# A change to a kernel

A Trainium2 kernel in Tile. Each change is traced through the code before it is run; then its result is given, and at the end why.

## The inputs

From the reference program:

~~~python
D_MODEL = 1024
BATCH = 1
SEQ = 1024
DEPTH = 2
N_META = 16
CHUNK = 64
N_PAD = (-N_META) % CHUNK
DN_HEADS = 4
DN_HEAD_DIM = 128
DN_WIDTH = DN_HEADS * DN_HEAD_DIM
SC_GROUPS = 4
SC_WIDTH = D_MODEL - DN_WIDTH
MIX_WIDTH = DN_WIDTH + SC_WIDTH
DN_CONV = 3
SC_CONV = 3
D_FF = ((-(-8 * D_MODEL // 3) + 255) // 256) * 256
RMS_EPS = 1e-6
L2_EPS = 1e-6
IN_SIZES = (3 * DN_WIDTH, DN_WIDTH, 2 * DN_HEADS, 2 * DN_HEADS, SC_WIDTH, SC_WIDTH, SC_WIDTH)
IN_WIDTH = 4 * DN_WIDTH + 4 * DN_HEADS + 3 * SC_WIDTH
kernel_name = "hymba_gdn_shortconv_encoder"
_drawn_inputs = setup_inputs
def setup_inputs(seed: int = 0) -> dict:
    key = jax.random.key(seed)
    ks = jax.random.split(key, 16)
    f32 = jnp.float32
    x = jax.random.normal(ks[0], (BATCH, SEQ, D_MODEL), f32)
    meta_tokens = jax.random.normal(ks[1], (N_META, D_MODEL), f32)
    norm1_w = 1.0 + 0.01 * jax.random.normal(ks[2], (DEPTH, D_MODEL), f32)
    w_in = jax.random.normal(ks[3], (DEPTH, D_MODEL, IN_WIDTH), f32) * D_MODEL ** -0.5
    conv_qkv_w = jax.random.normal(ks[4], (DEPTH, DN_CONV, 3 * DN_WIDTH), f32) * DN_CONV ** -0.5
    a_log = jnp.log(jax.random.uniform(ks[5], (DEPTH, 2, DN_HEADS), f32, minval=1.0, maxval=16.0))
    dt = jnp.exp(jax.random.uniform(ks[6], (DEPTH, 2, DN_HEADS), f32,
                                    minval=math.log(1e-3), maxval=math.log(1e-1)))
    dt_bias = dt + jnp.log(-jnp.expm1(-dt))
    dn_norm_w = 1.0 + 0.01 * jax.random.normal(ks[7], (DEPTH, DN_HEAD_DIM), f32)
    sc_conv_w = jax.random.normal(ks[8], (DEPTH, SC_CONV, SC_WIDTH), f32) * SC_CONV ** -0.5
    w_out = jax.random.normal(ks[9], (DEPTH, MIX_WIDTH, D_MODEL), f32) * MIX_WIDTH ** -0.5
    norm2_w = 1.0 + 0.01 * jax.random.normal(ks[10], (DEPTH, D_MODEL), f32)
    w_gate_up = jax.random.normal(ks[11], (DEPTH, D_MODEL, 2 * D_FF), f32) * D_MODEL ** -0.5
    w_down = jax.random.normal(ks[12], (DEPTH, D_FF, D_MODEL), f32) * D_FF ** -0.5
    final_norm_w = 1.0 + 0.01 * jax.random.normal(ks[13], (D_MODEL,), f32)
    return {"x": x, "meta_tokens": meta_tokens, "norm1_w": norm1_w, "w_in": w_in,
            "conv_qkv_w": conv_qkv_w, "a_log": a_log, "dt_bias": dt_bias,
            "dn_norm_w": dn_norm_w, "sc_conv_w": sc_conv_w, "w_out": w_out,
            "norm2_w": norm2_w, "w_gate_up": w_gate_up, "w_down": w_down,
            "final_norm_w": final_norm_w}
def setup_inputs(seed=0):
    import zlib
    import numpy as np
    out = dict(_drawn_inputs(seed))
    spreads = {}
    factors = {'meta_tokens': 2.865,
     'norm1_w': 3.116,
     'dn_norm_w': 8.0,
     'norm2_w': 6.153,
     'final_norm_w': 5.486}
    for name, (base, spread) in spreads.items():
        noise = np.random.default_rng([zlib.crc32(name.encode()), seed]).standard_normal(out[name].shape)
        drawn = base * np.exp(spread * noise) if base else spread * noise
        out[name] = __import__('jax').numpy.asarray(drawn.astype(out[name].dtype))
    for name, factor in factors.items():
        out[name] = (out[name] * factor).astype(out[name].dtype)
    return out
~~~

## The kernel

This version passes the check below. Parts that the changes do not touch are left out, as marked.

~~~python
from contextlib import ExitStack
import concourse.bass as bass
import concourse.tile as tile
from concourse import mybir
from concourse._compat import with_exitstack
F32 = mybir.dt.float32
F32R = mybir.dt.float32r
BF16 = mybir.dt.bfloat16
AF = mybir.ActivationFunctionType
ALU = mybir.AluOpType
DEPTH = 2
D = 1024
KT = 8
NMETA = 16
L = 1040
# ... lines 16 to 32 left out
def trunk(ctx: ExitStack, tc: tile.TileContext, xT, w_in, w_ba, w_out, w_gu, w_dn,
          par_d, alog_d, dtb_d, cst_d, eye_d, out):
    nc = tc.nc
    sb = ctx.enter_context(tc.tile_pool(name="sb", bufs=1))
# ... lines 37 to 49 left out
    def c4k(tag="c"):
        return sb.tile([128, L], F32, tag="c", bufs=2, name=nm(tag))
# ... lines 52 to 62 left out
    def after(ins, prev):
        if prev is not None:
            tc.add_manual_dep(ins.ins, prev.ins.name, dep, reason="order")
        return ins
# ... lines 67 to 70 left out
    tt = nc.vector.tensor_tensor
# ... lines 72 to 85 left out
    jobs, jobs2, jobs3 = [], [], []
# ... lines 87 to 91 left out
            return f()
        here = tc.cur_priority
        at_prio(cell[0])
        r = f()
        cell[0] = tc.cur_priority
        at_prio(here)
        return r
    def wsplit(src, hi, lo, raw=None):
        kk = src.shape[1]
        if raw is None:
            raw = wp.tile([128, WK, 128], F32, tag="raw", bufs=2, name=nm("raw"))
        dma(raw[:, 0:kk, :], src)
        whi_done[0] = hasten(wpr, lambda: act(out=hi, in_=raw[:, 0:kk, :], func=AF.Copy))
        whi_done[1] = hasten(wpr, lambda: tt(out=lo, in0=raw[:, 0:kk, :], in1=hi.bitcast(F32), op=ALU.subtract))
    def wload(src, nk):
        res = []
        step = min(nk, WK)
        for k0 in range(0, nk, step):
            kk = min(step, nk - k0)
            hi = wp.tile([128, WK, 128], F32R, tag="whi", name=nm("whi"))
            lo = wp.tile([128, WK, 128], F32R, tag="wlo", name=nm("wlo"))
            wsplit(src[:, k0:k0 + kk, :], hi[:, 0:kk, :], lo[:, 0:kk, :])
            for k in range(kk):
# ... lines 115 to 121 stand in the diff
            ps = (pool or pacc)()
            K = len(xs)
            here = tc.cur_priority
            if mmp[0] is not None:
                at_prio(mmp[0])
            ks = order if order and n1 == L else range(K)
            for i, k in enumerate(ks):
                (wh, wl), (xh, xl) = ws[k], xs[k]
                mm(ps[:, :n], wh, xh[:, n0:n1], start=(i == 0), stop=False)
                mm(ps[:, :n], wh, xl[:, n0:n1], start=False, stop=False)
                last_mm[0] = mm(ps[:, :n], wl, xh[:, n0:n1], start=False, stop=(i == K - 1))
            ends_.append(last_mm[0])
            if mmp[0] is not None:
                mmp[0] = tc.cur_priority
                at_prio(here)
# ... lines 137 to 143 stand in the diff
            for q in (jobs, jobs2, jobs3):
                f = q.pop(0) if q else None
                if f is not None:
                    f()
    def split_scaled(h, wcol, xh, xl):
        act(out=xh, in_=h, func=AF.Copy, scale=wcol)
        return stt(out=xl, in0=h, scalar=wcol, in1=xh.bitcast(F32), op0=ALU.mult, op1=ALU.subtract)
    def add_sq(h, ss, first, add=nc.vector.tensor_tensor, dve=False, prev=None):
        if first:
            after(act(out=ss, in_=h, func=AF.Square), prev)
        else:
            sq = c4k("sq")[:, 0:h.shape[1]]
            if dve:
                after(tt(out=sq, in0=h, in1=h, op=ALU.mult), prev)
            else:
                after(act(out=sq, in_=h, func=AF.Square), prev)
            add(out=ss, in0=ss, in1=sq, op=ALU.add)
    cols = {}
    def finish_rstd(ss, chunks):
        for j, (n0, n1) in enumerate(chunks):
            n = n1 - n0
            ps = bank("abb"[j])
            mm(ps[:, :n], ones, ss[:, n0:n1], start=True, stop=True)
            act(out=ss[:, n0:n1], in_=ps[:, :n], func=AF.Sqrt, scale=1.0 / D, bias=cols["eps"])
            nc.vector.reciprocal(out=ss[:, n0:n1], in_=ss[:, n0:n1])
    def finish_bc(ss, n0, n1, dst, ps=None, r=None):
        e = (n1 - n0) // 4
        sums = ps is None
        ps = bank("a") if sums else ps
        for j in range(4 if sums else 0):
            mm(ps[32 * j:32 * j + 32, 0:e], ones[:, 0:32], ss[:, n0 + e * j:n0 + e * j + e], start=True, stop=True, skip_group_check=True)
        r = (c4k("r") if r is None else r)[:, 0:e]
        act(out=r, in_=ps[:, 0:e], func=AF.Sqrt, scale=1.0 / D, bias=cols["eps"])
        nc.vector.reciprocal(out=r, in_=r)
        dma(dst[:, 0:e], r.rearrange("(a b) c -> a b c", b=32)[:, 0, :])
        if 4 * e == L:
            dma(ss[:, n0:n1], dst.rearrange("a e -> (a e)").partition_broadcast(128))
        else:
            dma(ss[:, n0:n1].rearrange("p (a e) -> p a e", a=4), dst[:, 0:e].partition_broadcast(128))
    S = [(("a0", "a1", "a2"), "a3"), (("b0", "b1", "b2"), "b3")]
    def new_x(tags):
        (t0, t1, t2), r = tags
        A, B, C = big(t0, F32R), big(t1, F32R), big(t2, F32R)
        R = [row(r, F32R, 3) for _ in range(3)] + [row(r + "f", F32R)]
        return [(A[:, k, :], B[:, k, :]) for k in range(4)] + [(C[:, k, :], R[k]) for k in range(4)]
    x = new_x(S[0])
    h0 = [big(S[1][0][0]), big(S[1][0][1])]
    ss = row("rstd")
# ... lines 192 to 201 left out
    for j, (n0, n1) in enumerate(FULL):
# ... lines 203 to 217 left out
    sqs = [sqs[:, i, :] for i in range(4)] + [c4k("sq") for _ in range(2)]
# ... lines 219 to 223 left out
        return tt(out=sqs[i], in0=hv[m], in1=hv[m], op=ALU.mult)
    def first_sums():
        order = (0, 4, 1, 5, 2, 6, 3, 7)
        for i0 in (0, 2, 4, 6):
            ready = [square(i, order[i]) for i in (i0, i0 + 1)]
            for i in (i0, i0 + 1):
                for j in range(4):
                    one = mm(fps[32 * j:32 * j + 32, 0:260], ones[:, 0:32], sqs[i][:, 260 * j:260 * j + 260], start=(i == 0), stop=(i == KT - 1), skip_group_check=True)
                    if i == i0 and j == 0:
                        after(one, ready[1])
# ... lines 234 to 243 left out
    nc.vector.memset(sel, 0.0)
    nc.vector.memset(sel[:, 3:4], 1.0)
    tt(out=sel2, in0=ident[:, 0:16], in1=ident[:, 32:48], op=ALU.add)
    for j in (2, 3):
        tt(out=sel2, in0=sel2, in1=ident[:, 32 * j:32 * j + 16], op=ALU.add)
    dma(misc, cst_d[:, C_MISC:C_MISC + 1])
    mask16 = misc[:, 0:1]
    cols["eps"] = epsc
    alog = sb.tile([128, 2, 8], F32, name="alog")
    dtb = sb.tile([128, 2, 8], F32, name="dtb")
    dma(alog, alog_d.partition_broadcast(128))
    dma(dtb, dtb_d.partition_broadcast(128))
    hsrc = xT
    for l in range(DEPTH):
        last = l == DEPTH - 1
        X, Y = S[l % 2], S[1 - l % 2]
        pcol = lambda c: par[:, l * P_L + c:l * P_L + c + 1]
        pcol2 = lambda c, n: par[:, l * P_L + c:l * P_L + c + n]
        rstd = ss
        base = tc.cur_priority
        o0 = 16 if last else 0
        ochunks = TAIL if last else FULL
        def inproj(i, evac, pool=None, chunks=FULL, order=None):
            ws = pre.pop(i) if i in pre else wload(w_in[l, i], KT)
# ... lines 268 to 274 stand in the diff
                nc.vector.tensor_copy(t[:, n0:n1], ps)
            return f
        def trow():
            return row(Y[1], F32, 3)
        def conv(src, dst, wc, prev=None):
            after(act(out=dst, in_=src, func=AF.Copy, scale=pcol(wc + 1)), prev)
            stt(out=dst[:, 1:L], in0=src[:, 0:L - 1], scalar=pcol(wc), in1=dst[:, 1:L], op0=ALU.mult, op1=ALU.add)
            stt(out=dst[:, 0:L - 1], in0=src[:, 1:L], scalar=pcol(wc + 2), in1=dst[:, 0:L - 1], op0=ALU.mult, op1=ALU.add)
        szd = dram.tile([4, 128, L], F32, name=nm("szd"))
        yd = dram.tile([4, 128, L], F32, name=nm("yd"))
        vkd = dram.tile([9, 128, 2, 512], F32, name=nm("vkd"))
        aqd = dram.tile([9, 2, 128, 512], F32, name=nm("aqd"))
        gd = dram.tile([72, 128], F32, name=nm("gd"))
        rnd = dram.tile([8, L], F32, name=nm("rnd"))
        od = dram.tile([9, 128, 512], F32, name=nm("od"))
        hd = dram.tile([KT, 128, L], F32, name=nm("hd"))
        m0d = dram.tile([2, 2, 4, 16, 16], F32, name=nm("m0d"))
        rsd = [dram.tile([4, 260], F32, name=nm("rsd")) for _ in range(2)]
        off = sb.tile([128, 2, 128], F32, tag="off", name=nm("off"))
        dma(off.rearrange("p a b -> p (a b)"), cst_d[:, C_NF:C_NF + 256])
        gt = big("P0")
        wr = gt[:, 3, 0:128].rearrange("p (k m) -> p k m", k=8)
        wb = gt[:, 3, 128:384].rearrange("p (k m) -> p k m", k=8)
        bat = gt[:, 0, :]
# ... lines 299 to 310 left out
        def gates():
            tt(out=bat, in0=bat, in1=rstd, op=ALU.mult)
# ... lines 313 to 367 left out
        kq = {"q": big(Y[0][1]), "k": big(Y[0][0])}
        QT, KTt = kq["q"], kq["k"]
        def normalise(dst, l2, r):
# ... lines 371 to 375 left out
            for h in range(H):
                bc = c4k("bc")
                qdma(bc, rnd[r + h].partition_broadcast(128))
                tt(out=dst[:, h, :], in0=dst[:, h, :], in1=bc, op=ALU.mult)
        def k_out(c, prev):
# ... lines 381 to 383 left out
            for h in range(H):
                after(nc.tensor.transpose(ps[:, h * 128:(h + 1) * 128], KTt[:, h, s0:s0 + 128], ident), prev if h == 0 else None)
# ... lines 386 to 405 left out
        Pd, Pv = [], []
# ... lines 407 to 410 left out
        def chunk_g(c):
            if not Pd:
                Pd.extend(sb.tile([128, 4 * L], F32, tag=f"P{d}", name=nm("P")) for d in range(2))
                Pv.extend(p[:, 0:4096].rearrange("p (q i) -> p q i", i=128) for p in Pd)
                p_ = sb.tile([128, 4 * L], F32, tag=Y[0][2], name=nm("ptm"))
                ptm.extend(p_[:, 512 * i:512 * i + 512].rearrange("p (h i) -> p h i", h=4) for i in range(8))
            n, s0 = span(c)
            for d in (dirs0 if c == 0 else (0, 1)):
                gr = ptm[(2 * c + d) % 8]
                adma(gr[0:n, :, 0:n], gd[36 * d + 4 * c:36 * d + 4 * c + 4, 0:n].partition_broadcast(n))
                for h in range(H):
                    stt(out=gr[0:n, h, 0:n], in0=gr[0:n, h, 0:n], scalar=nGb[0:n, d, c, h:h + 1], in1=off[0:n, d, 0:n], op0=ALU.subtract, op1=ALU.add)
                act(out=gr[0:n, :, 0:n], in_=gr[0:n, :, 0:n], func=AF.Exp, scale=-1.0)
                if c > 0 or not last:
                    adma(dtd[c, d].rearrange("p (h i) -> p h i", h=4)[0:n, :, 0:n], gr[0:n, :, 0:n])
        def chunk_p(c):
            n, s0 = span(c)
            kk = bank("b").rearrange("p (h i) -> p h i", h=4)
            for h in range(H):
                end = mm(kk[:, h, 0:n], KTt[:, h, s0:s0 + 128], KTt[:, h, s0:s0 + n], start=True, stop=True)
                if h == 0:
                    after(end, last_mm[0])
            k_out(c, end)
            for d in (dirs0 if c == 0 else (0, 1)):
                gr = ptm[(2 * c + d) % 8]
                P0 = t2k("p0")[0:16, :, 0:16] if c == 0 else None
                dst = P0 if c == 0 else Pv[d][:, 4 * c - 4:4 * c, :]
                tt(out=dst, in0=kk[0:n, :, 0:n], in1=gr[0:n, :, 0:n], op=ALU.mult)
                if c == 0:
                    dma(m0d[d, 0].rearrange("h j i -> j h i"), P0)
                    def meta(d=d):
                        mt = t2k("mt").rearrange("p a b -> p (a b)")[0:4].rearrange("p (w a b) -> p w a b", w=2, a=16)
                        Wm, Zm = mt[:, 0], mt[:, 1]
                        Tm = t2k("mt").rearrange("p a b -> p (a b)")[0:4, 0:256].rearrange("p (a b) -> p a b", a=16)
                        dma(Wm, m0d[d, 0])
                        dma(Zm, eye_d[0:4, :, :][:, 0:16, 0:16])
                        for s in (range(15, 0, -1) if d == 0 else range(0, 15)):
                            r0, r1, a0, a1 = (0, s, s, 16) if d == 0 else (s + 1, 16, 0, s + 1)
                            sh = [4, r1 - r0, a1 - a0]
                            ptt(out=Tm[:, r0:r1, a0:a1], in0=Wm[:, r0:r1, s:s + 1].to_broadcast(sh), in1=Zm[:, s:s + 1, a0:a1].to_broadcast(sh), op=ALU.mult)
                            ptt(out=Zm[:, r0:r1, a0:a1], in0=Zm[:, r0:r1, a0:a1], in1=Tm[:, r0:r1, a0:a1], op=ALU.subtract)
                        dma(m0d[d, 1], Zm)
                        pack(Z0[d][:, 0:16], m0d[d, 1])
                    metas.append(meta)
            if c in (0, 5) and metas:
                metas.pop(0)()
        def chunk_a0():
            qk = bank("b")
            low(lambda: [mm(qk[32 * h:32 * h + 32, 0:16], KTt[:, h, 0:32], QT[:, h, 0:16], start=True, stop=True, skip_group_check=True) for h in range(H)])
            for d in range(2):
                dt_ = t2k("dt")[:, 0, 0:16]
                nc.vector.memset(dt_, 0.0)
                pack(dt_, dtd[0, d].rearrange("p (h i) -> h p i", h=4)[:, 0:16, 0:16])
                tt(out=at0[d][:, 0:16], in0=qk[:, 0:16], in1=dt_, op=ALU.mult)
        def chunk_a(c):
            if c == 0:
                return None if last else chunk_a0()
            n, s0 = span(c)
            qk = bank("b").rearrange("p (h i) -> p h i", h=4)
            low(lambda: [mm(qk[0:n, h, 0:n], KTt[:, h, s0:s0 + n], QT[:, h, s0:s0 + n], start=True, stop=True) for h in range(H)])
            for d in (0, 1):
                dt_ = t2k("dt")
                adma(dt_[0:n, :, 0:n], dtd[c, d].rearrange("p (h i) -> p h i", h=4)[0:n, :, 0:n])
                tt(out=dt_, in0=qk[0:n, :, 0:n], in1=dt_[0:n, :, 0:n], op=ALU.mult)
                dma(aqd[c, d], dt_.rearrange("p a b -> p (a b)"))
        B = [slice(32 * b, 32 * b + 32) for b in range(4)]
        inv = {}
        def sub_start():
            tile_ = big(Y[0][2]).rearrange("p a b -> p (a b)")
            inv["W"], inv["X"] = tile_[:, 0:2048], tile_[:, 2048:4096]
            W, Xi = (inv[n].rearrange("p (d a b) -> p d a b", d=2, a=32) for n in "WX")
            dg = [c4k("x")[:, 0:1024].rearrange("p (a b) -> p a b", a=32) for _ in range(2)]
# ... lines 483 to 489 stand in the diff
            Tm = c4k("Tm")
            for j in range(0, 31):
                sh = [128, 2, 31 - j, j + 1]
                t = Tm[:, 0:2 * sh[2] * sh[3]].rearrange("p (d a b) -> p d a b", d=2, a=sh[2])
                tt(out=t, in0=W[:, :, j + 1:32, j:j + 1].to_broadcast(sh), in1=Xi[:, :, j:j + 1, 0:j + 1].to_broadcast(sh), op=ALU.mult)
                tt(out=Xi[:, :, j + 1:32, 0:j + 1], in0=Xi[:, :, j + 1:32, 0:j + 1], in1=t, op=ALU.subtract)
        def invert():
# ... lines 497 to 505 stand in the diff
            pairs = [(0, 0, 1), (0, 2, 3), (1, 3, 2), (1, 1, 0)]
# ... lines 507 to 517 stand in the diff
            def view(t, c):
                return t.rearrange("p (q c) -> p q c", c=c)
            banks_ = {}
            def first(part):
                if part == 0:
                    banks_["1"] = [view(bank("f"), 32) for _ in halves]
                pss = banks_["1"]
                def turn(q):
                    out = []
                    for i in range(2):
                        out += [mm(pss[i][B[s ^ 2 * i], q, :], Pv[d][B[f], 16 * i + q, B[s]], XB[d][B[f], 16 * i + q, :], **kw) for (d, f, s) in pairs]
                    return out
                low(lambda: [turn(q) for q in range(8 * part, 8 * part + 8)][0][0], True)
                if part == 1:
                    act(out=QS[:, halves[0], :], in_=pss[0], func=AF.Copy, scale=-1.0)
                    act(out=QS[H64[0], halves[1], :], in_=pss[1][H64[1]], func=AF.Copy, scale=-1.0)
                    act(out=QS[H64[1], halves[1], :], in_=pss[1][H64[0]], func=AF.Copy, scale=-1.0)
            def second_third(qs, part):
                if part == 0:
                    banks_["2"] = [view(bank(t), 32) for t in "bf"]
                ps2, ps3 = banks_["2"]
                def turn(q):
                    out = [mm(ps2[B[f], q - qs.start, :], QS[B[s], q, :], Pv[d][B[s], q, B[s]], **kw) for (d, f, s) in pairs]
                    return out + [mm(ps3[B[s], q - qs.start, :], Pv[d][B[s], q, B[s]], QS[B[s], q, :], **kw) for (d, f, s) in (pairs[0], pairs[2])]
                low(lambda: [turn(q) for q in range(qs.start + 8 * part, qs.start + 8 * part + 8)][0][0], True)
                if part == 0:
                    return
                for d, f, s in (pairs[0], pairs[2]):
                    fo = 32 * (f % 2)
                    nc.vector.tensor_copy(XF[B[s], qs, fo:fo + 32], ps3[B[s]])
                for i, (d, f, s) in enumerate(pairs):
                    if i % 2:
                        act(out=Pv[d][B[f], qs, B[s]], in_=ps2[B[f]], func=AF.Copy)
                    else:
                        nc.vector.tensor_copy(Pv[d][B[f], qs, B[s]], ps2[B[f]])
            eights = [slice(8 * i, 8 * i + 8) for i in range(4)]
            def fourth():
                pss = [view(bank("fb"[i % 2]), 64) for i in range(4)]
                def turns(i):
                    out = []
                    for q in range(8):
                        for j in (i, i + 1):
                            for d in range(2):
                                F_, S_ = H64[d], H64[1 - d]
                                out.append(mm(pss[j][S_ if j == i else F_, q, :], Pv[d][F_, 8 * j + q, S_], XF[F_, 8 * j + q, :], **kw))
                    return out
                low(lambda: [turns(i) for i in (0, 2)][0][0], True)
                for j in range(4):
                    if j % 2 == 0:
                        act(out=XS[:, eights[j], :], in_=pss[j], func=AF.Copy, scale=-1.0)
                    else:
                        act(out=XS[H64[0], eights[j], :], in_=pss[j][H64[1]], func=AF.Copy, scale=-1.0)
                        ts(out=XS[H64[1], eights[j], :], in0=pss[j][H64[0]], scalar1=-1.0, scalar2=None, op0=ALU.mult)
            def fifth():
                pss = [view(bank("fb"[i % 2]), 64) for i in range(4)]
                def turns(i):
                    out = []
                    for q in range(8):
                        for j in (i, i + 1):
                            for d in range(2):
                                F_, S_ = H64[d], H64[1 - d]
                                out.append(mm(pss[j][F_ if j == i else S_, q, :], XS[S_, 8 * j + q, :], Pv[d][S_, 8 * j + q, S_], **kw))
                    return out
                low(lambda: [turns(i) for i in (0, 2)][0][0], True)
                for j in range(4):
                    for d in range(2):
                        F_, S_ = H64[d], H64[1 - d]
                        to, ps = Pv[d][F_, eights[j], S_], pss[j][F_ if j % 2 == 0 else S_]
                        if d == 0:
# ... lines 587 to 593 stand in the diff
            if which not in l2s:
                l2s[which] = bank("f")
            for j, (n0, n1) in enumerate([(260 * j, 260 * j + 260) for j in range(4)]):
                one = mm(l2s[which][32 * j:32 * j + 32, :n1 - n0], sel[:, 3 - q:35 - q], sq_[:, n0:n1], start=(q == 0), stop=(q == 3), skip_group_check=True)
                if j == 0:
                    after(one, last_mm[0])
            if q == 3 and which == "k":
                normalise(KTt, l2s["k"], 4)
            elif q == 3:
                query_lengths(l2s["q"])
        def query_lengths(l2):
            r4 = t2k("r4").rearrange("p a b -> p (a b)")[:, 0:260]
            nc.vector.tensor_copy(r4, l2[:, 0:260])
            for h in range(H):
                qdma(rnd[h].rearrange("(a c) -> a c", a=4), r4.rearrange("(a b) c -> a b c", b=32)[:, h, :])
            rows = t2k("rows").rearrange("p a b -> p (a b)")[:, 0:128]
            nc.gpsimd.memset(rows, 0.0)
            for h in range(H):
                qdma(rows[9 * h:9 * h + 1, 0:16], rnd[h:h + 1, 0:16])
                qdma(rows[9 * h + 1:9 * h + 9, :], rnd[h, 16:L].rearrange("(c p) -> c p", p=128))
            def turn():
                ps = pa()
                low(lambda: nc.tensor.transpose(ps[:, 0:128], rows, ident))
                ts(out=g[:, 0].rearrange("p c h -> p h c"), in0=ps[:, 0:36].rearrange("p (h c) -> p h c", h=4), scalar1=HD * EPS, scalar2=HD * EPS * EPS, op0=ALU.mult, op1=ALU.add)
                if not last:
                    m0_col(2, g[:, 0, 0, :])
            jobs.append(turn)
        def lengths(which, q, row_, buf):
            act(out=row_, in_=row_, func=AF.Silu)
            act(out=buf, in_=row_, func=AF.Square)
            jobs.append(lambda: sums(which, q, buf))
# ... lines 625 to 629 left out
        if l == 0:
            opened = [trow(), trow()]
            ws = [pre.pop(4), pre.pop(5)]
            for n0n1 in FULL:
                for t, w, pool in zip(opened, ws, (None, lambda: bank("f"))):
                    dense(w, x, [n0n1], to_row_late(t), pool)
                    if n0n1[1] == L and pool is None:
                        first_sums()
                        gate_rows()
        for pos, i in enumerate(seq):
            hh = pos % 4
            if pos == 2:
                evp[0] = base - 60000
            lov[0] = pos > 3
            late = pos < (2, 1)[l]
            if pos < len(opened):
                t = opened[pos]
            else:
                t = trow()
                inproj(i, to_row_late(t) if late else to_row(t))
            if late:
                tt(out=t, in0=t, in1=rstd, op=ALU.mult)
            dst = (QT if i < 4 else KTt)[:, hh, :]
# ... lines 653 to 673 stand in the diff
        def z_tile(m):
            t = trow()
            inproj(12 + m, to_row(t), chunks=ochunks)
            t = t[:, o0:L]
            act(out=t, in_=t, func=AF.Silu)
            ts(out=t, in0=t, scalar1=pcol(P_DN), scalar2=None, op0=ALU.mult)
            dma(szd[m][:, o0:L], t)
        def low(f, hold=False):
            here = tc.cur_priority
            at_prio(mmp[0])
            one = f()
            if hold:
                after(one, last_mm[0])
            mmp[0] = tc.cur_priority
            at_prio(here)
        def v_store(i, v, c0):
            ps = pa()
            if c0 == 0:
                low(lambda: nc.tensor.transpose(ps[:, 0:128], v[:, 0:128], ident))
                vm = t2k("vm")[0:32, 0, :]
                here = tc.cur_priority
                at_prio(evp[0])
                nc.vector.tensor_copy(vm, ps[0:32, 0:128])
                evp[0] = tc.cur_priority
                at_prio(here)
                dma(vkd[0, 0:32, 0, i * 128:(i + 1) * 128], vm)
            else:
                vt = v[:, 16 + 128 * (c0 - 1):16 + 128 * (c0 + 3)]
                for c in range(4):
                    low(lambda: nc.tensor.transpose(ps[:, c * 128:(c + 1) * 128], vt[:, 128 * c:128 * c + 128], ident))
                act(out=vt, in_=ps, func=AF.Copy)
                adma(vkd[c0:c0 + 4, :, 0, i * 128:(i + 1) * 128].rearrange("c p e -> p c e"), vt.rearrange("p (c e) -> p c e", c=4))
        ca = [0, 1, 8, 2, 7, 3, 6, 4, 5]
        for i in range(4):
            t = trow()
            inproj(8 + i, to_row(t))
            v = trow() if i % 2 == 0 else row(Y[1] + "f")
            conv(t, v, P_CV + 3 * (8 + i))
            act(out=v, in_=v, func=AF.Silu)
            jobs.extend([lambda i=i, v=v, c0=c0: v_store(i, v, c0) for c0 in (0, 1, 5)])
        def sc_tile(i):
            t0 = trow()
            inproj(16 + 3 * i, to_row(t0))
# ... lines 717 to 723 stand in the diff
            conv(t0, t2, P_SC + 3 * i)
            if i < 3:
                t1 = trow()
                inproj(18 + 3 * i, to_row(t1), chunks=ochunks)
                tt(out=t2[:, o0:L], in0=t2[:, o0:L], in1=t1[:, o0:L], op=ALU.mult)
                dma(yd[i][:, o0:L], t2[:, o0:L])
            else:
                tt(out=t2, in0=t2, in1=rstd, op=ALU.mult)
                inproj(18 + 3 * i, times(t2), chunks=ochunks, order=(4, 5, 6, 7, 0, 1, 2, 3))
            return t2
        y3 = None
        for j, q in enumerate((4, 5, 0, 6, 7, 1, 2, 3)):
            lov[0] = j < 2
# ... lines 737 to 743 stand in the diff
                z_tile(q - 4)
        mmp[0] = None
        evp[0] = None
        assert not (jobs or jobs2 or jobs3)
        top = tc.cur_priority
        rec = sb.tile([128, 4 * L], F32, tag=Y[0][2], name=nm("rec"))
        O = QT
        St = [t2k("S") for _ in range(2)]
        qso = [t2k("qs") for _ in range(2)]
        vvs = [c4k("vv") for _ in range(2)]
        bk = [[bank("f"), bank("f")], [bank("b"), bank("b")]]
        fin = row(Y[1] + "f")
        nfin = [0]
        done = set()
        read = {}
        def v4(t, p=128):
            return t[0:p].rearrange("p (h e) -> p h e", h=4)
        ready, ends = [{}, {}], [None, None]
        def scan_step(d, c, first, final, tied=False, behind=None):
            n, s0 = 128, 16 + 128 * (c - 1)
            base = d * 2048
            V, K, A, sz = (rec[:, base + 512 * i:base + 512 * i + 512].rearrange("p (h e) -> p h e", h=4) for i in range(4))
            dma(V[0:n].rearrange("p h e -> p (h e)"), vkd[c, 0:n, 0, :])
# ... lines 767 to 769 left out
            Zs = [Pv[d][:, (c - 1) * 4 + h, :] for h in range(4)]
# ... lines 771 to 775 left out
            def gm(*args, **kw):
                one = mm(*args, **kw)
                if opened[0] is not None and tied:
                    after(one, ready[1 - d].get(opened[0]) if tied == 1 else ends[1 - d])
                if opened[0] == "A":
                    after(one, behind)
# ... lines 782 to 786 left out
            if first:
                r = V
            else:
# ... lines 790 to 794 left out
                for h in range(H):
                    ready[d]["B"] = stt(out=r[0:n, h, :], in0=ks[0:n, h, :], scalar=negE[0:n, d, c, h:h + 1], in1=V[0:n, h, :], op0=ALU.mult, op1=ALU.add)
            qs = None
            if not first:
                qs = qso[d]
                for h in range(H):
                    gm(b1[0:n, h, :], QT[:, h, s0:s0 + n], St[d][:, h, :], start=True, stop=True)
                for h in range(H):
                    act(out=qs[0:n, h, :], in_=b1[0:n, h, :], func=AF.Copy, scale=negE[0:n, d, c, h:h + 1])
            yield
            vr = b1
            group("B")
# ... lines 807 to 821 left out
            if not final:
                for h in range(H):
                    if first:
# ... lines 825 to 828 left out
            if c not in done:
                done.add(c)
                if first:
                    act(out=vs.rearrange("p h e -> p (h e)"), in_=pof, func=AF.Copy)
                else:
                    tt(out=vs, in0=po, in1=qs, op=ALU.subtract)
                dma(od[c], vs.rearrange("p h e -> p (h e)"))
            else:
                finalize(c, n, s0, pof, qs, sz)
        def meta_step(d, tied=False, behind=None):
# ... lines 839 to 843 left out
            vn, qs = vv[:, 0:128], qso[d].rearrange("p h e -> p (h e)")[:, 0:128]
            P = [slice(32 * h, 32 * h + 32) for h in range(H)]
            J = [slice(32 * h, 32 * h + 16) for h in range(H)]
            def heads(ps, lhs, rhs, ph=None, start=True, stop=True):
                for h in range(H):
                    one = mm(ps[P[h], 0:128], lhs(h), rhs(h), start=start, stop=stop, skip_group_check=True)
                    if h == 0 and ph and tied:
                        after(one, ready[1 - d].get(ph) if tied == 1 else ends[1 - d])
                    if h == 0 and ph == "A":
                        after(one, behind)
                ends[d] = one
            if d == 0:
                dma(K, vkd[0, 0:32, 1, :].rearrange("t (h e) -> h t e", h=4))
                yield
                heads(b1, lambda h: Z0[0][J[h], :], lambda h: V[J[h], :], "B")
# ... lines 859 to 866 left out
                if tied:
                    after(one, ready[1].get("C") if tied == 1 else ends[1])
# ... lines 869 to 872 left out
            ready[d]["B"] = stt(out=vn, in0=b0[:, 0:128], scalar=m0[:, 1:2], in1=V, op0=ALU.mult, op1=ALU.add)
            heads(b1, lambda h: QT[:, h, 0:32], lambda h: St[d][:, h, :])
            act(out=qs, in_=b1[:, 0:128], func=AF.Copy, scale=m0[:, 1:2])
            yield
            heads(b1, lambda h: Z0[1][J[h], :], lambda h: vn[J[h], :], "B")
# ... lines 878 to 885 left out
            tt(out=o, in0=b1[:, 0:128], in1=qs, op=ALU.subtract)
# ... lines 887 to 895 left out
        def finalize(c, n, s0, pof, qs, sz):
# ... lines 897 to 901 left out
            tt(out=o, in0=o, in1=qs[0:n], op=ALU.subtract)
# ... lines 903 to 916 left out
        for group in order:
            steps = []
            for i, (d, s) in enumerate(group):
                c, tied, behind = s if d == 0 else 8 - s, len(group) > 1 and 1 + i, ends_[-3] if s == 8 else None
                steps.append(meta_step(d, tied, behind) if c == 0 else scan_step(d, c, s == 0, s == (8, nb - 1)[d], tied, behind))
# ... lines 922 to 940 left out
        for i in range(4):
# ... lines 942 to 944 left out
            yt.append(t)
            ys.append((yh[:, i, :], row(X[1], F32R, 3) if i < 3 else row(X[1] + "f", F32R)))
        for j, (n0, n1) in enumerate(chunks):
            for t, (hi, lo) in zip(yt, ys):
                after(act(out=hi[:, n0:n1], in_=t[:, n0:n1], func=AF.Copy), read.get((1, 2)) if j and not last else None)
                tt(out=lo[:, n0:n1], in0=t[:, n0:n1], in1=hi[:, n0:n1].bitcast(F32), op=ALU.subtract)
        def add_h(m, then=None):
            def f(ps, n0, n1):
                tt(out=hr[m][:, n0:n1], in0=ps, in1=hr[m][:, n0:n1], op=ALU.add)
                if then is not None:
                    then(n0, n1)
            return f
        def next_norm(m, xm, wcol, ss):
            def f(n0, n1):
                split_scaled(hr[m][:, n0:n1], wcol, xm[0][:, n0:n1], xm[1][:, n0:n1])
                add_sq(hr[m][:, n0:n1], ss[:, n0:n1], m == 0)
# ... lines 961 to 967 left out
        NB = 2 * E
        cut = [o0 + E * i for i in range(5)]
        hcut = [[(cut[1], cut[2]), (cut[2], cut[3])], [(cut[0], cut[1]), (cut[3], cut[4])]]
        for (n0, n1) in hcut[0] + hcut[1]:
# ... lines 972 to 981 left out
        ss = row("rstd")
        def out_part(z, m):
# ... lines 984 to 987 left out
            else:
                sq = c4k("sq")[:, 0:NB].rearrange("p (g e) -> p g e", g=2)
                act(out=sq, in_=v, func=AF.Square)
                tt(out=sv, in0=sv, in1=sq, op=ALU.add)
# ... lines 992 to 1033 left out
        def prod(ps, w, t, j, first, stop=True, prev=None):
            nk = w[0].shape[1]
            for k in range(nk):
                cs = slice(CW * j, CW * j + CW)
                th, tl = (t[0][k], t[1][k]) if isinstance(t[0], list) else (t[0][:, k, :], t[1][:, k, :])
                one = mm(ps[:, :CW], w[0][:, k, :], th[:, cs], start=first and k == 0, stop=False, skip_group_check=True)
                if prev is not None and k == 0:
                    after(one, prev)
# ... lines 1042 to 1061 left out
        def early_weights(i):
            f, q = EARLY[i]
            A = raw4("raw")
            dma(A, w_gu[l, f, 0, :, 4 * q:4 * q + 4, :])
            ew[f, q] = w_op(A, True)
        def early_part(f, q):
            w = ew.pop((f, q))
            if q == 0:
                early[f] = (row(Y[1], F32, 3), row(X[1], F32, 3)) if f < 3 else (row((X, Y)[f % 2][1] + "f"), c4k())
# ... lines 1071 to 1135 left out
        def behind(ins):
            return after(ins, read_out.get(at[0] - 2))
# ... lines 1138 to 1147 left out
        def s_raw(n):
            r = n // 2
            if ("S", r) not in dw:
                dw["S", r] = row(Y[1], F32, 3) if r < 3 else c4k("S") if r < 5 else row(X[1] + "f")
# ... lines 1152 to 1164 left out
        def s_under(f):
            adds = []
            for i, n in enumerate({18: range(0, 4), 19: range(4, 8), 20: (8, 9), 21: (10, 11)}.get(f, ())):
# ... lines 1168 to 1180 left out
                adds.append((S, S, o))
# ... lines 1182 to 1201 left out
        def t_raw(i):
            return dw["B"][:, 7 * NB:8 * NB] if i == 8 else dw["Tr"][:, NB * i:NB * i + NB]
        def b_room(n=1):
# ... lines 1205 to 1211 left out
            return dw["B"][:, c0:c0 + n * NB]
# ... lines 1213 to 1244 left out
        for n in range(12):
            under[n + (15 if last else 3)].append(lambda n=n: s_sum("S2", n))
            under[n + 49].append(lambda n=n: s_sum("S3", n))
        for t in range(4, NP * 7):
            u = max(0, 4 * (t // 3 - 1) - 1 + t % 3)
            under[max(0, u - 4)].append(lambda t=t: t_load(t))
            under[u].append(lambda t=t: t_pair(t))
        for u in range(LEAD, len(UNITS)):
            under[u - LEAD].append(lambda u=u: w_unit(u))
# ... lines 1254 to 1271 left out
        def halves(t, n):
# ... lines 1273 to 1275 left out
        def block_rows():
            rows.extend(row(Y[1], F32R, 3) for _ in range(3))
            rows.append(row(X[1], F32R, 3))
            us.extend(row(X[1], F32, 3) for _ in range(2))
        def block_operands(late):
            (b11, c11), (b12, c12), (b21, c21), (b22, c22) = ([t.bitcast(F32) for t in quarter(k, j)] for k in (0, 2) for j in (0, 1))
            va, vb = (t.rearrange("p (k e) -> p k e", k=2) for t in halves(c4k("t"), 2 * E))
            x, cx, y, cy = (b22, c22, b12, c12) if late else (b12, c12, b11, c11)
            def put(n, v):
                h, w = (t.rearrange("p (k e) -> p k e", k=2) for t in halves(rows[n], 2 * E))
# ... lines 1286 to 1289 left out
            after(tt(out=va, in0=x, in1=y, op=ALU.subtract), gate[0])
# ... lines 1291 to 1296 left out
        def row_end(f, g, u, adds):
# ... lines 1298 to 1303 left out
            for to, r, o in adds:
                after(tt(out=to, in0=r, in1=o, op=ALU.add), row_done if f < FT - 1 else row_before)
# ... lines 1306 to 1312 left out
        for f in range(FT):
# ... lines 1314 to 1326 left out
            if even:
                keep = c4k("keep")
                s4 = keep[:, 0:512].rearrange("p (k m) -> p k m", k=4)
            elif odd:
# ... lines 1331 to 1333 left out
                smt = c4k("sm")
# ... lines 1335 to 1375 left out
            def block():
                P = [pbank(), ps["c", 1] if NJ == 2 else pbank(), ps["c", 0]]
                A, (B, C, D) = kw, bw
                def bp(b, w, k, t, first=False):
                    wh, wl = (v[:, k:k + 2, :] for v in w)
                    for i in range(2):
                        mm(P[b][:, :E], wh[:, i, :], t[0][:, i, :], start=first and i == 0, stop=False, skip_group_check=True)
# ... lines 1383 to 1389 left out
                bp(2, B, 0, TB[0], True)
                tt(out=d22, in0=c, in1=d21, op=ALU.add)
                bp(1, B, 2, TB[1], True)
# ... lines 1393 to 1453 left out
            if f == NE:
                gate.append(row_before)
# ... lines 1456 to 1460 left out
        dw["B"] = flat(Y[0][1])
# ... lines 1462 to 1467 left out
        def plain_row(f):
            u = dw.pop(("u", f))
            del held["u", f], held["v", f]
# ... lines 1471 to 1473 left out
            rest.append((ax[:, f, :], lo))
        wds = []
        fin_w = []
        def last_weights(m):
            if not fin_w:
                fin_w.append(flat(Y[0][2], F32R)[:, 0:4096].rearrange("p (m k e) -> p m k e", m=8, k=4))
                rows = [row(Y[1], F32R, 3) for _ in range(3)] + [row(Y[1] + "f", F32R)]
                fin_w.append([r[:, 512 * q:512 * q + 512].rearrange("p (k e) -> p k e", k=4) for r in rows for q in range(2)])
            hi, lo = fin_w[0][:, m], fin_w[1][m]
            wsplit(w_dn[l, m, :, 0:NF, :], hi, lo, raw4(("raw", "ck2")[m % 2]))
            wds.append([(hi[:, k], lo[:, k]) for k in range(4)])
# ... lines 1485 to 1488 left out
        for i in range(NF):
            u = (42, 44, 46, 70)[i]
            under[u - 3].append(lambda i=i: plain_load(i))
            under[u].append(lambda i=i: plain_row(i))
        for u, (p, b, m) in enumerate(UNITS):
            if b == 1 and p in FIRST:
                dh, z = FIRST[p]
                q = 4 * dh + m
                after(dma(half(hr[q][:, o0:L], z), half(hd[q][:, o0:L], z)), begun[u - 2])
# ... lines 1498 to 1526 left out
        ss = row("rstd")
# ... lines 1528 to 1532 left out
        else:
            def last_scale(n0, n1, ps, e):
                r = c4k("r")[:, 0:e]
                act(out=r, in_=ps[:, 0:e], func=AF.Sqrt, scale=1.0 / D, bias=cols["eps"])
# ... lines 1537 to 1551 left out
            for (n0, n1) in FIN:
# ... lines 1553 to 1555 left out
                def summed(v, first, end):
                    for j in range(4):
                        mm(ps[32 * j:32 * j + 32, 0:e], ones[:, 0:32], v[:, e * j:e * j + e], start=first, stop=end, skip_group_check=True)
                for m in range(KT):
# ... lines 1560 to 1563 left out
                    else:
                        summed(sv, True, False)
                        sq = c4k("sq")[:, 0:n1 - n0]
                        act(out=sq, in_=h, func=AF.Square)
                        summed(sq, False, True)
# ... lines 1569 to 1581 left out
def layout(**inp):
# ... lines 1583 to 1592 left out
    for i in range(4):
        for base in (2576, 3088, 2064):
            order.append(wi[:, :, base + 128 * i:base + 128 * i + 128])
# ... lines 1596 to 1627 left out
def kernel(**inputs):
# ... lines 1629 to 1634 left out
    for name in _NAMES:
        arrays[f"in_{name}"] = lay[name]
        args.append(nc.dram_tensor(f"in_{name}", lay[name].shape, mybir.dt.from_np(lay[name].dtype), kind="ExternalInput").ap())
    args.append(nc.dram_tensor("out_0", (8, 128, 1024), F32, kind="ExternalOutput").ap())
# ... lines 1639 to 1643 left out
~~~

## The check

Each version is built for the chip and then run in the instruction-level simulator with its race detector on. The run must end, and the outputs must be finite and agree with the reference within bounds. A version can fail by a data race, a semaphore race, a deadlock, NaN or inf, wrong values, a read of memory that it has not written, or a refusal by the build. The simulator fills memory that was never written with NaN and refuses most reads of bytes that still belong to an earlier tile. Tile gives a tile its slot at its first write; tiles of one tag take their slots in the order in which the code first writes them, while other ready work may be reordered; a deadlock over slots is found when the kernel is built.

## Change 1, to the kernel above

~~~diff
--- before.py
+++ after.py
@@ -115,7 +115,7 @@
                 res.append((hi[:, k, :], lo[:, k, :]))
         return res
     last_mm = [None]
-    ends_ = []
+    ends_, evacs = [], []
     def dense(ws, xs, chunks, evac, pool=None, order=None):
         for (n0, n1) in chunks:
             n = n1 - n0
@@ -137,7 +137,7 @@
             here = tc.cur_priority
             if evp[0] is not None:
                 at_prio(evp[0])
-            evac(ps[:, :n], n0, n1)
+            evacs.append(evac(ps[:, :n], n0, n1))
             if evp[0] is not None:
                 evp[0] = tc.cur_priority
                 at_prio(here)
@@ -268,7 +268,7 @@
             dense(ws, x, chunks, evac, pool, order)
         def to_row(t):
             def f(ps, n0, n1):
-                tt(out=t[:, n0:n1], in0=ps, in1=rstd[:, n0:n1], op=ALU.mult)
+                return tt(out=t[:, n0:n1], in0=ps, in1=rstd[:, n0:n1], op=ALU.mult)
             return f
         def to_row_late(t):
             def f(ps, n0, n1):
@@ -483,7 +483,11 @@
             for d in range(2):
                 dma(Xi[:, d], eye_d)
                 for b in range(4):
-                    act(out=dg[d][B[b]], in_=Pv[d][B[b], :, B[b]], func=AF.Copy)
+                    if d == 0:
+                        act(out=dg[d][B[b]], in_=Pv[d][B[b], :, B[b]], func=AF.Copy)
+                    else:
+                        nc.vector.tensor_copy(dg[d][B[b]], Pv[d][B[b], :, B[b]])
+            for d in (1, 0):
                 nc.vector.transpose(out=W[:, d] if d == 0 else W[:, d].rearrange("p r c -> p c r"), in_=dg[d].rearrange("p q i -> p i q"))
         def substitute():
             W, Xi = (inv[n].rearrange("p (d a b) -> p d a b", d=2, a=32) for n in "WX")
@@ -497,9 +501,9 @@
             Xi = inv["X"].rearrange("p (d a b) -> p d a b", d=2, a=32)
             XB = [c4k("e")[:, 0:1024].rearrange("p (q c) -> p q c", q=32) for _ in range(2)]
             ZB = inv["W"].rearrange("p (d q i) -> p d q i", d=2, q=32)
-            for d in range(2):
+            def turn_back(d):
                 rows, cols = (Xi[:, d], Xi[:, d].rearrange("p i c -> p c i"))[::1 - 2 * d]
-                nc.vector.transpose(out=XB[d].rearrange("p q c -> p c q"), in_=cols)
+                after(nc.vector.transpose(out=XB[d].rearrange("p q c -> p c q"), in_=cols), evacs[-1])
                 nc.vector.transpose(out=ZB[:, d].rearrange("p q i -> p i q"), in_=rows)
                 for b in range(4):
                     act(out=Pv[d][B[b], :, B[b]], in_=ZB[B[b], d], func=AF.Copy)
@@ -507,11 +511,12 @@
             XF = inv["W"].rearrange("p (q c) -> p q c", q=32)
             QS = inv["X"][:, 0:1024].rearrange("p (q c) -> p q c", q=32)
             XS = inv["X"].rearrange("p (q c) -> p q c", q=32)
-            for d, f, s in (pairs[0], pairs[2]):
-                fo, so = 32 * (f % 2), 32 * (s % 2)
-                nc.vector.tensor_copy(XF[B[f], :, fo:fo + 32], XB[d][B[f]])
-                nc.vector.tensor_copy(XF[B[s], :, so:so + 32], XB[d][B[s]])
-                nc.vector.memset(XF[B[f], :, so:so + 32], 0.0)
+            def fill():
+                for d, f, s in (pairs[0], pairs[2]):
+                    fo, so = 32 * (f % 2), 32 * (s % 2)
+                    nc.vector.tensor_copy(XF[B[f], :, fo:fo + 32], XB[d][B[f]])
+                    nc.vector.tensor_copy(XF[B[s], :, so:so + 32], XB[d][B[s]])
+                    nc.vector.memset(XF[B[f], :, so:so + 32], 0.0)
             halves = [slice(0, 16), slice(16, 32)]
             H64 = [slice(0, 64), slice(64, 128)]
             kw = dict(start=True, stop=True, skip_group_check=True)
@@ -587,7 +592,7 @@
                             act(out=to, in_=ps, func=AF.Copy)
                         else:
                             nc.vector.tensor_copy(to, ps)
-            return ([lambda i=i: first(i) for i in range(2)] + [None] + [lambda qs=qs, i=i: second_third(qs, i) for qs in halves for i in range(2)]
+            return ([lambda: turn_back(0), lambda: (turn_back(1), fill()), None] + [lambda i=i: first(i) for i in range(2)] + [None] + [lambda qs=qs, i=i: second_third(qs, i) for qs in halves for i in range(2)]
                     + [None, fourth, None, fifth])
         l2s = {}
         def sums(which, q, sq_):
@@ -653,21 +658,16 @@
             if l == 0 and pos == 0:
                 pre[seq[2]] = wload(w_in[l, seq[2]], KT)
             conv(t, dst, P_CV + 3 * i, whi_done[0] if l == 0 and pos == 0 else None)
-            if i >= 4:
-                lengths("k", hh, dst, t)
+            lengths("kq"[i < 4], hh, dst, t)
             if pos == 2:
                 g, negG, nGb, negE, gl, bkd = gates()
             nxt = seq[pos + 1] if pos < 7 else 8
             if nxt not in pre and pos + 1 >= len(opened):
                 pre[nxt] = wload(w_in[l, nxt], KT)
             if pos == 3:
-                jobs2.extend([None, lambda: chunk_g(0)])
-                jobs2.extend([lambda c=c: (chunk_p(c), chunk_g(c + 1)) for c in range(8)] + [lambda: chunk_p(8)])
-        for hh in range(4):
-            lengths("q", hh, QT[:, hh, :], c4k("sq"))
-        qs_ = jobs[-4:]
-        del jobs[-4:]
-        jobs.extend([None, None, None, lambda: [f() for f in qs_]])
+                jobs2.extend([None, lambda: chunk_g(0), None, None])
+                jobs2.append(lambda: (chunk_p(0), chunk_g(1), chunk_p(1), chunk_g(2)))
+                jobs2.extend([lambda c=c: (chunk_p(c), chunk_g(c + 1)) for c in range(2, 8)] + [lambda: chunk_p(8)])
         sub_start()
         substitute()
         mmp[0] = base + 1000000
@@ -717,7 +717,7 @@
             tt(out=t0, in0=t0, in1=rstd, op=ALU.mult)
             def times(t):
                 def f(ps, n0, n1):
-                    tt(out=t[:, n0:n1], in0=ps, in1=t[:, n0:n1], op=ALU.mult)
+                    return tt(out=t[:, n0:n1], in0=ps, in1=t[:, n0:n1], op=ALU.mult)
                 return f
             inproj(17 + 3 * i, times(t0))
             t2 = trow()
@@ -737,7 +737,7 @@
             if j == 1:
                 jobs2.extend([lambda c=c: chunk_a(c) for c in ca])
             if j == 1:
-                jobs3.extend([None] * 10 + invert())
+                jobs3.extend([None] * 7 + invert())
             if q < 4:
                 y3 = sc_tile(q)
             else:
~~~

### Trace

1. The hunks, in order.
- a, b. `evacs` is new; `dense` appends each `evac` return value.
- c, h. `to_row` and `times` return their `tt`.
- d. `sub_start`: the `d == 1` copies from `Pv[1]` into `dg[1]` (tag "c") move to VectorE; the transposes into `W` follow, in order 1, 0.
- e. `invert`: the loop becomes `turn_back(d)`, ordered after `evacs[-1]`; it writes `XB` (tag "c"), `ZB` and `Pv`. The `XF` writes become `fill`.
- f. The job list gains three leading entries.
- g. `lengths` runs for q inside the loop with `t` as buffer; `jobs2` is rescheduled; the bundled q sums go.
- i. `jobs3` padding drops from 10 to 7.

2. Job clock. Each `dense` chunk pops one entry from each queue. The `"abb"[j]` indexing and `zip(opened, ...)` over `FULL` fit three chunks per `inproj`; `FULL` itself is left out. The old code confirms it: 11 `jobs2` entries queued at pos 3, 12 pops in pos 4 to 7, all traced before `sub_start` reads `Pv`.

3. New `jobs2` count: 4 + 1 + 6 + 1 = 12 entries against 12 pops.
- pos 4: None, `chunk_g(0)`, None.
- pos 5: None, the double entry (p0, g1, p1, g2), then p2 with g3.
- pos 6: p3, p4, p5.
- pos 7: p6, p7 with g8, `chunk_p(8)`.
The last entry is traced in the last chunk of pos 7, before `sub_start()`. `Pv[d][:, 4*c-4:4*c]` is written for c = 1 to 8, all 32 rows. `ptm[(2c+d) % 8]` for c = 0, 1, 2 uses 0 to 5, with no overlap inside the double entry. `normalise(KTt)` pops with the fourth k sums in pos 4, chunk 0, ahead of `chunk_p(0)`.

4. Order of k and q. `pos == 3` queues work that needs `KTt`, so pos 0 to 3 are k and pos 4 to 7 are q (`seq` is left out). `"kq"[i < 4]` gives "q" for i < 4, matching `dst = (QT if i < 4 else KTt)`.

5. Does `t` survive until `sums` reads it? `act(out=buf, ... Square)` overwrites `t` after `conv` has read it. `sums(q, hh)` pops in chunk 0 of the next `inproj`. Tag `Y[1]` has three slots; one new `trow` is opened in between. For hh = 3 the next `inproj` is `8 + 0`, writing a new `t`, so two rows are live. `v` comes later. The slot frees once the four matmuls finish, and they depend on nothing later.

6. The bank of `l2s["q"]`. Before, all four q sums were traced together. Now `bank("f")` is first written in pos 5, chunk 0 and held until `query_lengths` in the first chunk of v-tile 0. `bk = [[bank("f"), bank("f")], ...]` shows tag "f" has at least two slots. `chunk_p` uses `bank("b")`. The `ps` allocation in `k_out` is left out. If it took "f", it would still rotate through the remaining slot, since `l2s["k"]` is released by `normalise`. The accumulation group keeps its own tile: `start=(q == 0)` per quadrant `32 * j`, and two live tiles do not share a bank. The Trainium skill, PSUM — Partial Sum Buffer, says a first matmul clears bits only in its own bank and written quadrants, so the interleaved matmuls leave this group intact.

7. `jobs` now. Each pos adds one entry and pops three. `turn`, appended during the q = 3 sums, pops in the next chunk. It writes `g[:, 0]`, and `g` exists since pos 2. `v_store` entries queue behind it: three added and three popped per tile, as before but with less backlog. `rnd[0:4]` are written earlier; `normalise` uses rows 4 to 7, disjoint.

8. Tag "c" around pos 7. The four `c4k("sq")` tiles are gone. `sub_start` writes `dg[0]`, `dg[1]` into both slots; `Tm` needs one freed. Both transposes are traced before `substitute` and read only `dg`. Transposing d = 1 first needs `dg[1]`, whose slot depends on older `bc` tiles and is taken after that of `dg[0]`. No cycle forms.

9. Legality in hunk d. `tensor_copy(dg[1][B[b]], Pv[1][B[b], :, B[b]])` is SBUF to SBUF, fp32, one input, same start partition 0/32/64/96. `fill` already has this shape of copy. Neighbours on VectorE are ordered by Tile through `dg`.

10. `jobs3` count. The old list had 2+1+4+4 = 11 entries plus 10 Nones, 21. The new list has 14 plus 7, also 21. Pops from j = 1 on, order 5, 0, 6, 7, 1, 2, 3: with three chunks, 3+9+3+3+27. With two-chunk `ochunks` in the last layer still far above 21. The assertion holds, and `first` onward pops at the same positions as before.

11. Which `evac` is `evacs[-1]`? `turn_back(0)` is entry 8, `turn_back(1)` entry 9. z tile 5 takes 3 pops (2 if `TAIL` has two chunks). `sc_tile(0)` then runs `to_row`, 3 pops, and `times`, 3 pops. Entries 8 and 9 land on pops 7 to 9, which are `times(t0)`; with two chunks, entry 9 lands there too: 2+3+3 = 8, so entry 9 is in `inproj(18)` with `to_row(t1)`. Both return a `tt`. `to_row_late` returns None, but is used only at pos < 2, and `after` skips None anyway. The edge points to an earlier traced VectorE instruction.

12. Can that edge deadlock? The evac needs its matmuls, a `pacc` bank and `t0`, or, for entry 9 with two chunks, `t1` and `rstd`. None of these needs a "c" slot. `XB[0]` and `XB[1]` now take their slots later, so they hold both "c" slots for a shorter stretch. Between the old write point (j = 1) and the new one, `chunk_a` uses `t2k`, and z and sc tiles use `trow`; no printed line takes "c". `evp` and `mmp` change priority only.

13. Aliases. `XF` and `ZB` share `inv["W"]`. `turn_back(0)` writes `ZB[:, 0]` and reads it into `Pv[0]`; `turn_back(1)` does the same for d = 1; `fill` follows in the same entry. The trace order equals the old one: both d, then the `XF` writes. `Xi` is read by both transposes before `first(1)` writes `QS` over `inv["X"]`. `first(0)`, entry 11, reads `XB` and `Pv` after entries 8 and 9. The closures take `d` as an argument; `pairs`, `XF` are bound at `invert()`. `Xi`, `ZB` are local and unchanged.

14. Readers of `Pv` between j = 1 and pop 9: `chunk_a` reads `dtd`, `KTt`, `QT`, not `Pv`. `QT` has its Silu applied per pos, before `chunk_a`. The later diagonal write is therefore not missed.

15. Weighing. No fault follows from the printed lines. The riskiest new access is the `l2s["q"]` bank held across the `chunk_p` jobs, closed by the two "f" slots in `bk`; next is the exact 12-of-12 fit, closed by `chunk_p(8)` popping before `sub_start()`. A slot deadlock at build is the remaining risk. The forecast is a pass.

Verdict before the run: it passes the check (chance of passing: 72 in 100).

### Result

The version passed the check.

## Why change 1 passed

A near version read memory that it had not written, or went out of bounds:

~~~text
RuntimeError: Attempt to read data for sbuf tensor P_105_837 (id: 85) accessed memory that's partially uninitialized
~~~

From that version to this one:

~~~diff
--- before.py
+++ after.py
@@ -667,5 +667,6 @@
             if pos == 3:
                 jobs2.extend([None, lambda: chunk_g(0), None, None])
-                jobs2.extend([lambda c=c: (chunk_p(c), chunk_g(c + 1)) for c in range(8)] + [lambda: chunk_p(8)])
+                jobs2.append(lambda: (chunk_p(0), chunk_g(1), chunk_p(1), chunk_g(2)))
+                jobs2.extend([lambda c=c: (chunk_p(c), chunk_g(c + 1)) for c in range(2, 8)] + [lambda: chunk_p(8)])
         sub_start()
         substitute()
~~~

The tightest place is the `jobs2` schedule. Each `dense` chunk pops one entry, and Tile builds dependencies from the order in which the code is traced, so `chunk_p(8)` must pop before `sub_start()` copies `Pv[d][B[b], :, B[b]]`, which spans all 32 `q` rows. The rule comes from the code.

The entries queued at `pos == 3` have four `inproj` calls (pos 4 to 7) of three chunks each: 12 pops. The change lengthens the lead from 2 entries to 4 (`[None, lambda: chunk_g(0), None, None]`). The line that pays for this is `jobs2.append(lambda: (chunk_p(0), chunk_g(1), chunk_p(1), chunk_g(2)))`, which merges two entries: 4 + 1 + 6 + 1 = 12, and `chunk_p(8)` pops in the last chunk of pos 7.

The near version lacks the merge: 4 + 8 + 1 = 13 entries. `chunk_p(8)` is traced after `sub_start()`, so `Pv[d][:, 4 * c - 4:4 * c, :]` for c = 8, rows 28 to 31, is unwritten when read. The message names `P_105_837`, a tile of `nm("P")`, as partially uninitialized. It names neither `d` nor the reader; the reader is likely a copy into `dg[d]`. The kernel before the change was protected by 2 + 8 + 1 = 11 entries. `FULL` is not printed, but 12 passing and 13 failing fits 12 pops. On a chip: not run.

The trace in hindsight. Step 3 decided it: 12 entries against 12 pops. Step 15 ranked this risk second, behind the "f" bank.

Step 7, "Each pos adds one entry and pops three": in layer 0, pos 0 and 1 take `opened[pos]` and pop none. Step 11, "entry 9 lands there too": with two chunks `times(t0)` ends at pop 2 + 3 + 3 = 8, so entry 9 falls in `inproj(18)`, as the step's next clause says. Neither affects the verdict.

Steps 2 (`FULL`), 4 (`seq`), 6 (`bank`, the bank of `k_out`) and 11 (`TAIL`) rested on left-out lines; 11 entries do not prove three chunks. The pass settles the slot-deadlock doubt over "f" and "c".

To carry over. When padding or entries of a deferred job queue change, count the entries against the pops that come before the first directly traced reader of what the last job writes, here `chunk_p(8)` against `sub_start()`.
